# A change to a kernel

A Trainium2 kernel in Tile. Each change is traced through the code before it is run; then its result is given, and at the end why.

## The inputs

From the reference program:

~~~python
D_MODEL = 1024
BATCH = 1
SEQ = 2048
DEPTH = 1
GRID_W = 64
ROPE_THETA = 10000.0
Q_BLOCK = 128
EPS = 1e-6
MLA_HEADS = 8
Q_LORA = 384
KV_LORA = 256
MLA_NOPE = 64
MLA_ROPE = 32
MLA_V = 64
MLA_QK = MLA_NOPE + MLA_ROPE
GQA_HEADS = 8
GQA_KV_HEADS = 2
GQA_HD = 64
IN_SPLITS = (Q_LORA, KV_LORA, MLA_ROPE, GQA_HEADS * GQA_HD, GQA_KV_HEADS * GQA_HD, GQA_KV_HEADS * GQA_HD)
IN_WIDTH = sum(IN_SPLITS)
MLA_OUT = MLA_HEADS * MLA_V
GQA_OUT = GQA_HEADS * GQA_HD
MIX_WIDTH = MLA_OUT + GQA_OUT
D_FF = int(math.ceil((8 * D_MODEL / 3) / 256) * 256)
kernel_name = "hybrid_mla_gqa_axial_encoder_block"
_drawn_inputs = setup_inputs
def setup_inputs(seed: int = 0) -> dict:
    key = jax.random.key(seed)
    ks = jax.random.split(key, 20)
    L = DEPTH
    def w(k, shape, fan_in):
        return jax.random.normal(k, shape, jnp.float32) * (fan_in ** -0.5)
    def gain(k, n):
        return 1.0 + 0.02 * jax.random.normal(k, (L, n), jnp.float32)
    return {
        "x": jax.random.normal(ks[0], (BATCH, SEQ, D_MODEL), jnp.float32),
        "norm1_g": gain(ks[1], D_MODEL),
        "w_in": w(ks[2], (L, D_MODEL, IN_WIDTH), D_MODEL),
        "q_a_norm_g": gain(ks[3], Q_LORA),
        "w_q_b": w(ks[4], (L, Q_LORA, MLA_HEADS * MLA_QK), Q_LORA),
        "kv_a_norm_g": gain(ks[5], KV_LORA),
        "w_kv_b": w(ks[6], (L, KV_LORA, MLA_HEADS * (MLA_NOPE + MLA_V)), KV_LORA),
        "mla_q_norm_g": gain(ks[7], MLA_QK),
        "mla_k_norm_g": gain(ks[8], MLA_QK),
        "gqa_q_norm_g": gain(ks[9], GQA_HD),
        "gqa_k_norm_g": gain(ks[10], GQA_HD),
        "mla_out_norm_g": gain(ks[11], MLA_OUT),
        "gqa_out_norm_g": gain(ks[12], GQA_OUT),
        "w_o": w(ks[13], (L, MIX_WIDTH, D_MODEL), MIX_WIDTH),
        "norm2_g": gain(ks[14], D_MODEL),
        "w_gate": w(ks[15], (L, D_MODEL, D_FF), D_MODEL),
        "w_up": w(ks[16], (L, D_MODEL, D_FF), D_MODEL),
        "w_down": w(ks[17], (L, D_FF, D_MODEL), D_FF),
    }
def setup_inputs(seed=0):
    import zlib
    import numpy as np
    out = dict(_drawn_inputs(seed))
    spreads = {}
    factors = {'q_a_norm_g': 5.767,
     'kv_a_norm_g': 2.945,
     'mla_q_norm_g': 5.577,
     'mla_k_norm_g': 4.836,
     'gqa_q_norm_g': 4.744,
     'gqa_k_norm_g': 4.756,
     'mla_out_norm_g': 5.149,
     'gqa_out_norm_g': 5.424,
     'norm2_g': 5.124}
    for name, (base, spread) in spreads.items():
        noise = np.random.default_rng([zlib.crc32(name.encode()), seed]).standard_normal(out[name].shape)
        drawn = base * np.exp(spread * noise) if base else spread * noise
        out[name] = __import__('jax').numpy.asarray(drawn.astype(out[name].dtype))
    for name, factor in factors.items():
        out[name] = (out[name] * factor).astype(out[name].dtype)
    return out
~~~

## The kernel

This version passes the check below. Parts that the changes do not touch are left out, as marked.

~~~python
import math
from contextlib import ExitStack
import numpy as np
import concourse.bass as bass
import concourse.tile as tile
from concourse import mybir
from concourse.masks import make_identity
from concourse._compat import with_exitstack
F32 = mybir.dt.float32
F32R = mybir.dt.float32r
BF16 = mybir.dt.bfloat16
AF = mybir.ActivationFunctionType
# ... lines 13 to 16 left out
P = 128
S = 2048
NT = S // P
D = 1024
KD = D // P
QL, KVL, ROPE, NOPE, QK, VD = 384, 256, 32, 64, 96, 64
H = 8
HD = 64
GKV = 2
# ... lines 26 to 30 left out
TAB = 2 * HD + 2 * ROPE
VW = 130
CH = 512
NCH = S // CH
def _bc(ap, axis, shape):
    return ap.unsqueeze(axis).to_broadcast(shape)
@with_exitstack
def hybrid_block_kernel(
    ctx: ExitStack,
    tc: tile.TileContext,
    x, norm1_g, w_in, q_a_norm_g, w_q_b, kv_a_norm_g, w_kv_b,
# ... lines 42 to 44 left out
):
# ... lines 46 to 48 left out
    w_in, w_q_b, w_kv_b, w_o = w_in[0], w_q_b[0], w_kv_b[0], w_o[0]
    w_gate, w_up, w_down = w_gate[0], w_up[0], w_down[0]
    dram = ctx.enter_context(tc.tile_pool(name="dram", bufs=1, space=DRAM))
    const = ctx.enter_context(tc.tile_pool(name="const", bufs=1))
    d_qh = dram.tile([H, QK, S], F32, name="d_qh")
    d_ql = dram.tile([H, QK, S], F32, name="d_ql")
    d_kh = dram.tile([H, QK, S], F32, name="d_kh")
    d_kl = dram.tile([H, QK, S], F32, name="d_kl")
    d_gqh = dram.tile([H, HD, S], F32, name="d_gqh")
    d_gql = dram.tile([H, HD, S], F32, name="d_gql")
    d_gkh = dram.tile([GKV, HD, S], F32, name="d_gkh")
    d_gkl = dram.tile([GKV, HD, S], F32, name="d_gkl")
    d_v = dram.tile([H + GKV, P, NT, VW], F32, name="d_v")
    d_one = dram.tile([1, S], F32, name="d_one")
    d_x1 = dram.tile([NT, P, D], F32, name="d_x1")
    d_h = dram.tile([NCH, P, KD, CH], F32, name="d_h")
    d_s = dram.tile([2, 7, P, KD // 2, CH], F32, name="d_s")
# ... lines 66 to 74 left out
    def pst(tag=None):
        uid[0] += 1
        if "a" in pools:
            return pools["a"].tile([P, CH], F32, tag="pa", name=f"pa_{uid[0]}")
        if tag is None:
            tag = TURN[turn[0] % len(TURN)]
            turn[0] += 1
        return pools["b"].tile([P, CH], F32, tag=tag, name=f"{tag}_{uid[0]}", bufs=BANKS[tag])
    def store(dst, src):
        nc.sync.dma_start(dst, src.bitcast(F32))
    def fetch(dst, src):
        nc.sync.dma_start(dst.bitcast(F32), src)
    NG = 23
    C_QA, C_KVA, C_MO, C_GO, C_N2, C_Q, C_K, C_IN = 0, 3, 5, 9, 13, 21, 22, 23
    grow1 = const.tile([KD, P], F32, name="grow1")
    grow = const.tile([NG, P], F32, name="grow")
    gcol = const.tile([P, NG + KD], F32, name="gcol")
    grq = const.tile([P, ROPE], F32, name="grq")
    grk = const.tile([P, ROPE], F32, name="grk")
    ggq = const.tile([P, HD], F32, name="ggq")
    ggk = const.tile([P, HD], F32, name="ggk")
# ... lines 96 to 98 left out
    nc.vector.memset(grow, 1.0)
    def load_gains():
        for g, c, n in ((q_a_norm_g, C_QA, 3), (kv_a_norm_g, C_KVA, 2), (mla_out_norm_g, C_MO, 4),
                        (gqa_out_norm_g, C_GO, 4), (norm2_g, C_N2, 8)):
            nc.sync.dma_start(grow[c:c + n, :], g.rearrange("o (k p) -> (o k) p", p=P))
        nc.sync.dma_start(grow[C_Q:C_Q + 1, 0:NOPE], mla_q_norm_g[:, 0:NOPE])
        nc.sync.dma_start(grow[C_K:C_K + 1, 0:NOPE], mla_k_norm_g[:, 0:NOPE])
        nc.sync.dma_start(grq, mla_q_norm_g[0, NOPE:QK].partition_broadcast(P))
        nc.sync.dma_start(grk, mla_k_norm_g[0, NOPE:QK].partition_broadcast(P))
    small = ctx.enter_context(tc.tile_pool(name="small", bufs=4))
    def rstd(dst, src, n):
# ... lines 110 to 113 left out
        nc.vector.tensor_scalar(out=v, in0=src, scalar1=1.0 / n, scalar2=EPS,
                                op0=ALU.mult, op1=ALU.add)
        nc.scalar.activation(out=t, in_=v, func=AF.Sqrt)
        nc.vector.reciprocal(dst, t)
        nc.vector.tensor_tensor(out=v, in0=v, in1=dst, op=ALU.mult)
        nc.vector.scalar_tensor_tensor(out=t, in0=v, scalar=-0.5, in1=dst, op0=ALU.mult, op1=ALU.mult)
        nc.vector.scalar_tensor_tensor(out=dst, in0=t, scalar=1.5, in1=dst, op0=ALU.add, op1=ALU.mult)
    def split_w(hi, lo, raw, col):
        nc.scalar.activation(out=hi, in_=raw, func=AF.Copy, scale=gcol[:, col:col + 1])
        nc.vector.scalar_tensor_tensor(out=lo, in0=raw, scalar=gcol[:, col:col + 1], in1=hi,
                                       op0=ALU.mult, op1=ALU.subtract)
    def mm3(dst, ah, al, bh, bl, first, last):
        nc.tensor.matmul(dst, ah, bh, start=first, stop=False)
        nc.tensor.matmul(dst, ah, bl, start=False, stop=False)
        nc.tensor.matmul(dst, al, bh, start=False, stop=last)
    def transpose_split(hi, lo, src, n):
        for b0 in range(0, n, 4):
            m = min(4, n - b0)
            tp = pst()
            for j in range(m):
                nc.tensor.transpose(tp[:, j * P:(j + 1) * P], src[:, (b0 + j) * P:(b0 + j + 1) * P], ident)
            hv = hi[:, b0:b0 + m, :].rearrange("p a b -> p (a b)")
            lv = lo[:, b0:b0 + m, :].rearrange("p a b -> p (a b)")
            nc.scalar.copy(hv, tp[:, 0:m * P])
            nc.vector.tensor_tensor(out=lv, in0=tp[:, 0:m * P], in1=hv, op=ALU.subtract)
    a_in, a_rest, a_ps = ExitStack(), ExitStack(), ExitStack()
    awi = a_in.enter_context(tc.tile_pool(name="awi", bufs=1))
    aw = a_rest.enter_context(tc.tile_pool(name="aw", bufs=1, side="right"))
    a1 = a_rest.enter_context(tc.tile_pool(name="a1", bufs=1, side="right"))
    a2 = a_rest.enter_context(tc.tile_pool(name="a2", bufs=2, side="right"))
    pools["a"] = a_ps.enter_context(tc.tile_pool(name="pa", bufs=8, space=PSUM))
    def gain_cols(src, c, n):
        gps = pst()
        nc.tensor.transpose(gps[:, 0:n], src, ident[:n, :n])
        nc.vector.tensor_copy(gcol[:, c:c + n], gps[:, 0:n])
    WIN = 1440
    wih = [awi.tile([P, WIN], F32R, name=f"wih{k}") for k in range(KD)]
    wil = [awi.tile([P, WIN], F32R, name=f"wil{k}") for k in range(KD)]
    wqh = [aw.tile([P, H * QK], F32R, name=f"wqh{k}") for k in range(3)]
# ... lines 153 to 159 stand in the diff
            tag, pool = slots[slot[0] % len(slots)]
            slot[0] += 1
            raw = pool.tile([P, c1 - c0], F32, tag=tag, name=f"raw_{col}_{k}_{c0}")
            nc.sync.dma_start(raw, w[k * P:(k + 1) * P, c0:c1])
            split_w(hi[:, c0:c1], lo[:, c0:c1], raw, col)
    st = {}
    def a_load(t):
        d = st[t] = {}
        d["x"] = xt = a2.tile([P, D], F32, tag="x", name=f"x_{t}")
        nc.sync.dma_start(xt, x[t * P:(t + 1) * P, :])
    def a_tab(t):
# ... lines 171 to 203 stand in the diff
                                     accum_out=ss[:, 3:4])
    def a_scal1(t):
        d = st[t]
        d["r"] = r = a2.tile([P, 8], F32, tag="r", name=f"r_{t}", bufs=3)
        rstd(r[:, 0:1], d["ss"][:, 0:1], D)
        nc.vector.tensor_tensor(out=r[:, 1:2], in0=r[:, 0:1], in1=r[:, 0:1], op=ALU.mult)
        tab = d["tab"]
        for nm, g in (("tq", ggq), ("tk", ggk)):
            d[nm] = tg = a2.tile([P, 2 * HD], F32, tag=nm, name=f"{nm}_{t}")
            nc.gpsimd.tensor_tensor(out=tg[:, 0:HD], in0=tab[:, 0:HD], in1=g, op=ALU.mult)
            tv = tg[:, HD:].rearrange("p (a f n) -> p a f n", a=2, f=2)
            sv = tab[:, HD:2 * HD].rearrange("p (a f n) -> p a f n", a=2, f=2)
            gv = g.rearrange("p (a f n) -> p a f n", a=2, f=2)
            for f in range(2):
                nc.gpsimd.tensor_tensor(out=tv[:, :, f, :], in0=sv[:, :, f, :], in1=gv[:, :, 1 - f, :], op=ALU.mult)
    def a_scal2(t):
        d = st[t]
        ss, r = d["ss"], d["r"]
        nc.vector.tensor_scalar(out=r[:, 2:5], in0=ss[:, 1:4], scalar1=r[:, 1:2], scalar2=None,
                                op0=ALU.mult)
        rstd(r[:, 5:6], r[:, 2:3], QL)
        rstd(r[:, 6:7], r[:, 3:4], KVL)
        nc.vector.tensor_scalar(out=r[:, 5:7], in0=r[:, 5:7], scalar1=r[:, 0:1], scalar2=None,
                                op0=ALU.mult)
        d["r2"] = r2 = a2.tile([P, 2], F32, tag="r2", name=f"r2_{t}", bufs=3)
        nc.vector.tensor_tensor(out=r2, in0=r[:, 5:7], in1=r[:, 5:7], op=ALU.mult)
    def rope(dst, src, cc, sn, nh, dim, nm, eng=None):
        eng = eng or nc.gpsimd
        t1 = a1.tile([P, H, HD], F32, tag="t1", name=f"t1_{nm}")
        t2 = a1.tile([P, H, HD], F32, tag="t2", name=f"t2_{nm}")
        n = dim // 4
        shp = [P, nh, dim]
        eng.tensor_tensor(out=t1[:, 0:nh, 0:dim], in0=src, in1=_bc(cc, 1, shp), op=ALU.mult)
        sv = src.rearrange("p h (a f n) -> p h a f n", a=2, f=2)
        tv = t2[:, 0:nh, 0:dim].rearrange("p h (a f n) -> p h a f n", a=2, f=2)
        nv = sn.rearrange("p (a f n) -> p a f n", a=2, f=2)
        for f in range(2):
            nc.gpsimd.tensor_tensor(out=tv[:, :, :, f, :], in0=sv[:, :, :, 1 - f, :],
                                    in1=_bc(nv[:, :, f, :], 1, [P, nh, 2, n]), op=ALU.mult)
        eng.tensor_tensor(out=dst, in0=t1[:, 0:nh, 0:dim], in1=t2[:, 0:nh, 0:dim], op=ALU.add)
    def head_sums(dst, src, nh, dim, nm):
        junk = a1.tile([P, D], F32, tag="junk", name=f"jh_{nm}")
        jv = junk[:, 0:nh * dim].rearrange("p (h d) -> p h d", d=dim)
        nc.scalar.activation(out=jv, in_=src, func=AF.Square)
        nc.vector.tensor_reduce(out=dst, in_=jv, axis=AX.X, op=ALU.add)
# ... lines 249 to 256 stand in the diff
        head_sums(hs[:, 0:H], qv, H, HD, f"gq{t}")
        head_sums(hs[:, H:H + GKV], kv, GKV, HD, f"gk{t}")
        nc.vector.tensor_scalar(out=hs, in0=hs, scalar1=r[:, 1:2], scalar2=None, op0=ALU.mult)
        rstd(hs, hs, HD)
        nc.vector.tensor_scalar(out=hs, in0=hs, scalar1=r[:, 0:1], scalar2=None, op0=ALU.mult)
        nc.vector.tensor_tensor(out=gqo, in0=qv, in1=_bc(hs[:, 0:H], 2, [P, H, HD]), op=ALU.mult)
# ... lines 263 to 290 stand in the diff
        for j in range(2):
            hsl = slice(j * nh, (j + 1) * nh)
            pt = pst()
            for k in range(3):
                mm3(pt[:, 0:nh * QK], d["ch"][:, k, :], d["cl"][:, k, :],
                    wqh[k][:, j * nh * QK:(j + 1) * nh * QK], wql[k][:, j * nh * QK:(j + 1) * nh * QK],
                    k == 0, k == 2)
            qv = pt[:, 0:nh * QK].rearrange("p (h d) -> p h d", d=QK)
            head_sums(hs[:, 0, hsl], qv, nh, QK, f"q{t}_{j}")
            nc.vector.tensor_scalar(out=hs[:, 0, hsl], in0=hs[:, 0, hsl], scalar1=r2[:, 0:1],
                                    scalar2=None, op0=ALU.mult)
            rstd(hs[:, 0, hsl], hs[:, 0, hsl], QK)
            nc.vector.tensor_scalar(out=hs[:, 0, hsl], in0=hs[:, 0, hsl], scalar1=r[:, 5:6],
# ... lines 304 to 309 stand in the diff
            for k in range(2):
                mm3(pt, d["ch"][:, 3 + k, :], d["cl"][:, 3 + k, :],
                    wkh[k][:, j * CH:(j + 1) * CH], wkl[k][:, j * CH:(j + 1) * CH], k == 0, k == 1)
            kv = pt.rearrange("p (h d) -> p h d", d=P)
            kn, vv = kv[:, :, 0:NOPE], kv[:, :, NOPE:P]
            head_sums(hs[:, 1, hsl], kn, nh, NOPE, f"k{t}_{j}")
            nc.vector.tensor_scalar(out=hs[:, 1, hsl], in0=hs[:, 1, hsl], scalar1=r2[:, 1:2],
                                    scalar2=r[:, 4:5], op0=ALU.mult, op1=ALU.add)
            rstd(hs[:, 1, hsl], hs[:, 1, hsl], QK)
            nc.vector.tensor_scalar(out=rn[:, 0, hsl], in0=hs[:, 1, hsl], scalar1=r[:, 6:7],
                                    scalar2=None, op0=ALU.mult)
            nc.vector.tensor_scalar(out=rn[:, 1, hsl], in0=hs[:, 1, hsl], scalar1=r[:, 0:1],
                                    scalar2=None, op0=ALU.mult)
            nc.vector.tensor_tensor(out=ko[:, hsl, 0:NOPE], in0=kn,
                                    in1=_bc(rn[:, 0, hsl], 2, [P, nh, NOPE]), op=ALU.mult)
            nc.scalar.activation(out=vst[:, hsl, VD:P], in_=vv, func=AF.Copy, scale=r[:, 6:7])
            nc.vector.scalar_tensor_tensor(out=vst[:, hsl, 0:VD], in0=vv, scalar=r[:, 6:7],
# ... lines 327 to 335 stand in the diff
            store(d_v[0:H, :, t, :].rearrange("h p c -> p h c"), vst[:, 0:H])
    def a_t4m(t, which="qk"):
        d = st.pop(t) if which[-1] == "k" else st[t]
        tok = slice(t * P, (t + 1) * P)
        for nm, src, col, dh, dl in (("q", d["qo"], C_Q, d_qh, d_ql), ("k", d["ko"], C_K, d_kh, d_kl)):
            if nm not in which:
                continue
            hi = a1.tile([QK, H, P], F32R, tag=f"{nm}st0", name=f"{nm}sh_{t}")
            lo = a1.tile([QK, H, P], F32R, tag=f"{nm}st1", name=f"{nm}sl_{t}")
            g = gcol[0:QK, col:col + 1]
            for b0 in range(0, H, 4):
                tp = pst()
                for j in range(4):
                    nc.tensor.transpose(tp[0:QK, j * P:(j + 1) * P], src[:, b0 + j, :], ident)
                hv = hi[:, b0:b0 + 4, :].rearrange("p a b -> p (a b)")
                lv = lo[:, b0:b0 + 4, :].rearrange("p a b -> p (a b)")
                nc.scalar.activation(out=hv, in_=tp[0:QK, :], func=AF.Copy, scale=g)
                nc.vector.scalar_tensor_tensor(out=lv, in0=tp[0:QK, :], scalar=g, in1=hv,
                                               op0=ALU.mult, op1=ALU.subtract)
            store(dh[:, :, tok].rearrange("h p s -> p h s"), hi)
            store(dl[:, :, tok].rearrange("h p s -> p h s"), lo)
    def a_t4g(t):
        d = st[t]
        tok = slice(t * P, (t + 1) * P)
        hi = a1.tile([P, 5, P], F32R, tag="gst0", name=f"gsh_{t}")
        lo = a1.tile([P, 5, P], F32R, tag="gst1", name=f"gsl_{t}")
        tp = pst()
        gq = d["gqo"].rearrange("p h d -> p (h d)")
        for j in range(4):
            nc.tensor.transpose(tp[:, j * P:(j + 1) * P], gq[:, j * P:(j + 1) * P], ident)
        nc.scalar.copy(hi[:, 0:4, :].rearrange("p a b -> p (a b)"), tp)
        nc.vector.tensor_tensor(out=lo[:, 0:4, :].rearrange("p a b -> p (a b)"), in0=tp,
                                in1=hi[:, 0:4, :].rearrange("p a b -> p (a b)"), op=ALU.subtract)
        tk = pst()
        nc.tensor.transpose(tk[:, 0:P], d["gko"].rearrange("p h d -> p (h d)"), ident)
        nc.scalar.copy(hi[:, 4, :], tk[:, 0:P])
        nc.vector.tensor_tensor(out=lo[:, 4, :], in0=tk[:, 0:P], in1=hi[:, 4, :], op=ALU.subtract)
        for tl, dq, dk in ((hi, d_gqh, d_gkh), (lo, d_gql, d_gkl)):
# ... lines 374 to 419 stand in the diff
    bs = b_stack.enter_context(tc.tile_pool(name="bs", reuse_waits="tile", bufs=2))
    UN = NT // 2
    QHB, QLB = 3, 2
    EXB, PHB, PLB = 3, 5, 6
    AHEAD = 24
    EARLY = 12
    HEADAT = 12
    GQA = dict(
        S=-1.6, E=-0.05, C=0.6, B=1.2, Cq=0.85, Bp=1.9, A=1.4, M=1.7, R=0.65, Sh=1.6, Sc=1.9, px=5.45,
        py=7.45, X=0.6, Y=0.75, Z=0.7, T=3.6, D=1.49,
        dx=[0.0, -0.5, -0.5, -0.5, -0.3, 0.0, -0.3, -0.6, -0.6, -0.35, -0.35, -0.35, -0.35, 0.4, 0.4, -0.1],
        dy=[0.6, 0.55, 0.35, 0.35, 0.35, 0.35, 0.35, 0.35, 0.35, 0.35, 0.1, 0.1, 0.1, 0.1, 0.1, 0.1],
        sums=[3, 4])
    MLA = dict(
        S=-1.75, E=-0.05, C=0.7, B=1.4, Cq=0.8, Bp=1.4, A=1.35, M=-4.1, R=0.5, Sh=1.6, Sc=1.2, px=5.9,
        py=7.35, X=1.0, Y=1.1, Z=0.75, T=3.85, D=2.1,
# ... lines 436 to 440 left out
    TOTAL = CHUNKS * NT
    WOAT = (TOTAL - 60, TOTAL - 40, TOTAL + 2, TOTAL + 4)
    heads, shared, late, late_v = {}, {}, [], []
    def load_head(n):
        h = ORDER[n]
        hd = heads[n] = {"mla": h < H, "col": h * VD}
        todo = []
        if h < H:
            hd["kh"] = kh = op.tile([QK + 1, S], F32R, tag="op0", name=f"kh_{h}")
            hd["kl"] = kl = op.tile([QK, S], F32R, tag="op1", name=f"kl_{h}")
            todo += [(kh[0:QK, :], d_kh[h]), (kl, d_kl[h])]
            one = kh[QK:QK + 1, :]
            vi = h
        else:
            g = h - H
            vi = H + g // (H // GKV)
# ... lines 457 to 459 left out
            else:
                hd["kk"] = kk = op.tile([P, S], F32R, tag="op0", name=f"kk_{h}")
                hd["k1"] = k1 = op.tile([HD + 1, S], F32R, tag="op1", name=f"k1_{h}")
                e = vi - H
                todo += [(kk[0:HD, :], d_gkh[e]), (kk[HD:P, :], d_gkl[e]), (k1[0:HD, :], d_gkh[e])]
                one = k1[HD:HD + 1, :]
        if n == 0:
            cut = S - 2 * P
            for dst, src in todo:
                fetch(dst[:, 0:cut], src[:, 0:cut])
            late.extend((dst[:, cut:S], src[:, cut:S]) for dst, src in todo)
        else:
            for dst, src in todo:
                fetch(dst, src)
        if one is not None:
            fetch(one, d_one)
            hd["v"] = v = op.tile([P, NT, VW], F32R, tag="opv", name=f"v_{h}")
            if n == 0:
                late_v.append((v, d_v[vi]))
            else:
                fetch(v, d_v[vi])
# ... lines 481 to 483 left out
    def load_q(u, lo):
        n, c = divmod(u, NCH)
        h = ORDER[n]
        cs = slice(c * CH, (c + 1) * CH)
        if lo:
            ql = bs.tile([QK, CH], F32R, tag="ql", name=f"ql_{u}", bufs=QLB)
# ... lines 490 to 492 left out
            else:
                fetch(ql[0:HD, :], d_gql[h - H, :, cs])
        else:
            qh = bs.tile([P, CH], F32R, tag="qh", name=f"qh_{u}", bufs=QHB)
            qs[u, 0] = qh
            if h < H:
                fetch(qh[0:QK, :], d_qh[h, :, cs])
            else:
                fetch(qh[0:HD, :], d_gqh[h - H, :, cs])
                fetch(qh[HD:P, :], d_gqh[h - H, :, cs])
# ... lines 503 to 511 left out
    def block(m):
        u, r = divmod(m, NT)
        return (u, r % 4, r // 4) if u == 0 else (u, r // 4, r % 4)
    def max_mm(m):
        u, qt, kc = block(m)
        hd = heads[u // NCH]
        if m % NT == 0:
# ... lines 519 to 521 left out
        qt_ = slice(qt * P, (qt + 1) * P)
        ks = slice(kc * CH, (kc + 1) * CH)
        pms[m] = pm = pst("mx")
        if hd["mla"]:
            nc.tensor.matmul(pm, qh[0:QK, qt_], hd["kh"][0:QK, ks], start=True, stop=True)
        else:
            nc.tensor.matmul(pm, qh[:, qt_], hd["kk"][:, ks], start=True, stop=True)
# ... lines 529 to 534 left out
    def shift_mm(u):
        pcs[u] = pc = pst("mx")
        nc.tensor.transpose(pc[0:4, 0:P], cms.pop(u)[1], ident)
    def shift_row(u):
        cr = bs.tile([4, P], F32R, tag="cr", name=f"cr_{u}")
        nc.scalar.activation(out=cr, in_=pcs.pop(u)[0:4, 0:P], func=AF.Copy, scale=-1.0)
        dst = qs[u, 0][QK:QK + 1, :] if mla(u) else qs[u, 1][HD:HD + 1, :]
        nc.scalar.dma_start(dst.bitcast(F32).rearrange("o (a b) -> o a b", a=4), cr.bitcast(F32))
    def score(g):
        u, kt = divmod(g, NT)
        hd = heads[u // NCH]
        qh, ql = qs[u, 0], qs[u, 1]
        ks = slice(kt * P, (kt + 1) * P)
        scs[g] = ps = pst("sc")
        if hd["mla"]:
            nc.tensor.matmul(ps, hd["kh"][0:QK, ks], ql, start=True, stop=False)
            nc.tensor.matmul(ps, hd["kl"][:, ks], qh[0:QK, :], start=False, stop=False)
            nc.tensor.matmul(ps, hd["kh"][:, ks], qh[0:QK + 1, :], start=False, stop=True)
        else:
            nc.tensor.matmul(ps, hd["kk"][:, ks], qh, start=True, stop=False)
            nc.tensor.matmul(ps, hd["k1"][:, ks], ql[0:HD + 1, :], start=False, stop=True)
    def expo(g):
# ... lines 557 to 562 left out
        nc.scalar.activation(out=out, in_=scs.pop(g) if row_sum(i) else out, func=AF.Exp,
                             scale=(QK if mla(g // NT) else HD) ** -0.5)
    def part(tiles, tag, i, bufs):
        if i not in tiles:
            tiles[i] = bw.tile([P, 2, CH], F32R, tag=tag, name=f"{tag}_{i}", bufs=bufs)
        return tiles[i]
    def high(g):
        i, e = divmod(g, 2)
        nc.scalar.copy(part(phs, "ph", i, PHB)[:, e], scs[g])
    def low(g):
        i, e = divmod(g, 2)
        nc.vector.tensor_tensor(out=part(pls, "pl", i, PLB)[:, e], in0=scs.pop(g), in1=phs[i][:, e],
                                op=ALU.subtract)
    def high_unit(i):
        nc.scalar.copy(part(phs, "ph", i, PHB), exs[i])
    def low_unit(i):
        nc.gpsimd.tensor_tensor(out=part(pls, "pl", i, PLB), in0=exs.pop(i), in1=phs[i], op=ALU.subtract)
    def add(i):
# ... lines 581 to 584 left out
        elif isinstance(accs[u], tuple):
# ... lines 586 to 591 left out
        if all(row_sum(k) for k in range(i + 1, (u + 1) * UN)):
            acc = accs[u][0]
            nc.gpsimd.tensor_tensor(out=acc[:, 0], in0=acc[:, 0], in1=acc[:, 1], op=ALU.add)
    def pv_high(g):
        u, kt = divmod(g, NT)
        if kt == 0:
            pxs[u] = pst("px")
        v = heads[u // NCH]["v"]
        nc.tensor.matmul(pxs[u], v[:, kt, 0:P], phs[g // 2][:, g % 2], start=kt == 0, stop=kt == NT - 1)
    def pv_low(g):
        u, kt = divmod(g, NT)
        i, e = divmod(g, 2)
        if kt == 0:
            pys[u] = pst("py")
        v, py = heads[u // NCH]["v"], pys[u][0:VD + 1, :]
        if row_sum(i):
            nc.tensor.matmul(py, tail1, phs[i][:, e], start=False, stop=False)
        nc.tensor.matmul(py, v[:, kt, VD:P + 1], pls[i][:, e], start=kt == 0, stop=kt == NT - 1)
# ... lines 610 to 620 left out
    def out_mm(u):
        o65 = o65s.pop(u)
        acc = accs.pop(u)[0]
        pts[u] = pt = pst("mx")
        pv = pt.rearrange("p (a b) -> p a b", b=P)
        for j in range(4):
            js = slice(j * P, (j + 1) * P)
            nc.tensor.transpose(pv[:, j, 0:VD + 1], o65[:, js], ident[0:VD + 1, 0:VD + 1])
            nc.tensor.matmul(pv[:, j, VD + 2:VD + 3], acc[:, 0, js], ones, start=True, stop=True)
    def out_div(u):
# ... lines 631 to 637 left out
        nc.vector.tensor_tensor(out=o_sb[c][:, :, col:col + VD], in0=pv[:, :, 0:VD],
                                in1=rd.to_broadcast([P, 4, VD]), op=ALU.mult)
    wo = []
    raws = {}
    def load_wo(k):
        raws[k] = raw = (bw if k < 4 else cw).tile([P, D], F32, tag="ex" if k < 4 else "raw", name=f"wr_{k}",
                                                   bufs=EXB if k < 4 else 2)
        nc.sync.dma_start(raw, w_o[k * P:(k + 1) * P, :])
    def split_wo(k):
        wt = (op if k < 4 else gp).tile([P, 2, D], F32R, tag=f"op{k % 2}", name=f"wo_{k}")
        wo.append(wt)
        split_w(wt[:, 0], wt[:, 1], raws.pop(k), C_MO + k)
    cst = {}
    def c_mix(t):
        d = cst[t] = {}
        ms = op.tile([P, 2, KD, P], F32R, tag="opv", name=f"ms_{t}")
        d["mh"], d["ml"] = ms[:, 0], ms[:, 1]
        transpose_split(d["mh"], d["ml"], o_sb[t // 4][:, t % 4, :], KD)
    t = NT - 1
    load_head(0)
    for u in range(QHB - 1):
# ... lines 659 to 670 stand in the diff
    a_ps.close()
    del pools["a"]
    pools["b"] = ctx.enter_context(tc.tile_pool(name="pb", reuse_waits="tile", bufs=1, space=PSUM))
    a_t4m(t)
    a_rest.close()
    os_ = ctx.enter_context(tc.tile_pool(name="os", reuse_waits="tile", bufs=4, side="right"))
    o_sb = [os_.tile([P, 4, D], F32, tag="o", name=f"o_{c}") for c in range(NCH)]
    b0 = b_stack.enter_context(tc.tile_pool(name="b0", reuse_waits="tile", bufs=1))
    bw = b_stack.enter_context(tc.tile_pool(name="bw", reuse_waits="tile", bufs=2))
    ones = b0.tile([P, 1], F32, name="ones")
    nc.gpsimd.memset(ones, 1.0)
    tail1 = b0.tile([P, VD + 1], F32R, name="tail1")
    nc.gpsimd.memset(tail1[:, 0:VD].bitcast(F32), 0.0)
    nc.gpsimd.memset(tail1[:, VD:VD + 1].bitcast(F32), 1.0)
    xs_ = [b0.tile([VD + 1, CH], F32, name=f"xs{i}") for i in range(2)]
# ... lines 686 to 688 left out
    def at(key, fn, *args):
        key = max(key, latest.get(fn, key))
        latest[fn] = key
        ops.append((key, len(ops), fn, args))
        return key
    for g in range(TOTAL):
        u, kt = divmod(g, NT)
# ... lines 696 to 703 left out
        elif g % 2 == 1:
# ... lines 705 to 708 left out
        if kt == NT - 1:
# ... lines 710 to 713 left out
            at(k + q["D"], out_div, u)
    for m in range(EARLY, TOTAL):
        u = m // NT
# ... lines 717 to 720 left out
        if m % NT == NT - 1:
            k = at(k + q["Sh"], shift_mm, u)
            at(k + q["Sc"], shift_row, u)
    for n in range(1, len(ORDER)):
        at((n - 1) * NCH * NT + HEADAT if n > 1 else -99, load_head, n)
    for u in range(CHUNKS):
        if u >= QHB - 1:
            at(NT * (u - QHB + 1) + 1.2, load_q, u, 0)
        if u >= QLB - 1:
            at(NT * (u - QLB + 1) + 1.2, load_q, u, 1)
# ... lines 731 to 733 left out
    ops.sort(key=lambda o: (round(o[0], 4), o[1]))
    engines = mybir.EngineType
    with tc.manual_schedule(engines={engines.PE, engines.Activation, engines.DVE, engines.Pool}):
        for _, _, fn, args in ops:
# ... lines 738 to 741 left out
    HK = KD // 2
# ... lines 743 to 754 left out
    def load_h(T):
        for kh in range(2):
            hraw[T, kh] = hr = os_.tile([P, HK, 2, CH], F32, tag="o", name=f"hr_{T}_{kh}")
# ... lines 758 to 760 left out
    def token_sum(T, i, q):
        early[i] = acc = fw.tile([P, CH], F32, tag="ss", name=f"ss_{T}_{i}_{q}")
        block_sum(nc.gpsimd, acc, RSUM[i], lambda blk: hraw[T, blk // 2][:, q, blk % 2, :], early)
        nc.sync.dma_start(d_s[T, i - 1, :, q, :], acc)
    fw = ctx.enter_context(tc.tile_pool(name="fw", reuse_waits="tile", bufs=2, side="right"))
    cw = c_stack.enter_context(tc.tile_pool(name="cw", reuse_waits="tile", bufs=2))
    for k in range(4, KD):
        load_wo(k)
        split_wo(k)
    with tc.tile_pool(name="c1", reuse_waits="tile", bufs=1) as c1:
        gn2 = c1.tile([P, D], F32, name="gn2")
        nc.sync.dma_start(gn2, norm2_g[0].partition_broadcast(P))
        def c_stat(t):
            d = cst[t]
            o = o_sb[t // 4][:, t % 4, :]
            d["ss"] = ss = c1.tile([P, 4], F32, tag="css", name=f"css_{t}", bufs=4)
            junk = c1.tile([P, CH], F32, tag="cj", name=f"cj_{t}")
            for g in range(2):
                nc.scalar.activation(out=junk, in_=o[:, g * CH:(g + 1) * CH], func=AF.Square,
                                     accum_out=ss[:, g:g + 1])
            rstd(ss[:, 0:2], ss[:, 0:2], CH)
            d["x1"] = c1.tile([P, D], F32, tag="x1", name=f"x1_{t}", bufs=2)
            nc.sync.dma_start(d["x1"], x[t * P:(t + 1) * P, :])
        def c_proj(t):
            d = cst[t]
            x1, ss = d["x1"], d["ss"]
            for g in range(2):
                for n in range(2):
                    cs = slice(n * CH, (n + 1) * CH)
                    pt = pst()
                    for k in range(4 * g, 4 * g + 4):
                        mm3(pt, d["mh"][:, k, :], d["ml"][:, k, :], wo[k][:, 0, cs], wo[k][:, 1, cs],
                            k == 4 * g, k == 4 * g + 3)
                    nc.vector.scalar_tensor_tensor(out=x1[:, cs], in0=pt, scalar=ss[:, g:g + 1], in1=x1[:, cs],
                                                   op0=ALU.mult, op1=ALU.add)
            nc.sync.dma_start(d_x1[t], x1)
            h2 = o_sb[t // 4][:, t % 4, :]
            nc.scalar.activation(out=h2, in_=x1, func=AF.Square, accum_out=ss[:, 2:3])
            rstd(ss[:, 3:4], ss[:, 2:3], D)
            nc.vector.scalar_tensor_tensor(out=h2, in0=x1, scalar=ss[:, 3:4], in1=gn2,
                                           op0=ALU.mult, op1=ALU.mult)
            d["h2"] = h2
        def c_h2(t):
            d = cst.pop(t)
            hs = fw.tile([P, KD, P], F32, tag="hs", name=f"hs_{t}", bufs=1)
            for b0 in (0, 4):
                tp = pst()
                for j in range(4):
                    nc.tensor.transpose(tp[:, j * P:(j + 1) * P], d["h2"][:, (b0 + j) * P:(b0 + j + 1) * P], ident)
                nc.scalar.copy(hs[:, b0:b0 + 4, :].rearrange("p a b -> p (a b)"), tp)
            b, o = divmod(t * P, CH)
            nc.sync.dma_start(d_h[b, :, :, o:o + P], hs)
        c_stat(0)
        for t in range(NT):
            if t + 1 < NT:
# ... lines 816 to 820 left out
            if t == NT // 2:
                load_h(0)
            elif t > NT // 2 and t - NT // 2 - 1 < HK:
                for i in (5, 6, 4, 7):
                    token_sum(0, i, t - NT // 2 - 1)
    c_stack.close()
    cp = ctx.enter_context(tc.tile_pool(name="cp", reuse_waits="tile", bufs=11, side="right"))
    with tc.tile_pool(name="gu", reuse_waits="tile", bufs=1) as gu:
        bop, raws, cs = {}, {}, {}
        def tokens_operand(T, i):
# ... lines 831 to 837 left out
            st_ = os_.tile([P, HK, CH], F32, tag="o", name=f"hs_{T}_{i}")
# ... lines 839 to 845 left out
        def load_gu(j, nm, T):
            w = w_gate if nm == "g" else w_up
            raws[nm] = raw = fw.tile([P, 2, KD, P], F32, tag="raw", name=f"r{nm}_{T}_{j}")
# ... lines 849 to 852 left out
        def product(T, j, nm, i):
            raw = raws[nm]
            def block(blk):
                return raw[:, blk // 2, (blk % 2) * HK:(blk % 2 + 1) * HK, :]
            eng = nc.gpsimd if nm == "g" else nc.vector
            ah = fw.tile([P, HK, P], F32R, tag="ah", name=f"ah_{nm}{T}_{j}_{i}", bufs=5)
# ... lines 859 to 876 left out
            def c(n):
                if (nm, n) not in cs:
                    cs[nm, n] = cp.tile([P, CH], F32, tag="c", name=f"c{nm}_{T}_{j}_{n}")
# ... lines 880 to 921 left out
            early[i] = acc = fw.tile([P, CH], F32, tag="ss", name=f"ws_{k}_{i}")
# ... lines 923 to 926 left out
        for half, ks in zip(asides, (range(HALF), range(HALF, NP))):
# ... lines 928 to 960 left out
    with tc.tile_pool(name="dg", reuse_waits="tile", bufs=6) as dg:
# ... lines 962 to 1067 left out
~~~

## The check

Each version is built for the chip and then run in the instruction-level simulator with its race detector on. The run must end, and the outputs must be finite and agree with the reference within bounds. A version can fail by a data race, a semaphore race, a deadlock, NaN or inf, wrong values, a read of memory that it has not written, or a refusal by the build. The simulator fills memory that was never written with NaN and refuses most reads of bytes that still belong to an earlier tile. Tile gives a tile its slot at its first write; tiles of one tag take their slots in the order in which the code first writes them, while other ready work may be reordered; a deadlock over slots is found when the kernel is built.

## Change 1, to the kernel above

~~~diff
--- before.py
+++ after.py
@@ -153,7 +153,7 @@
     wql = [aw.tile([P, H * QK], F32R, name=f"wql{k}") for k in range(3)]
     wkh = [aw.tile([P, H * P], F32R, name=f"wkh{k}") for k in range(2)]
     wkl = [aw.tile([P, H * P], F32R, name=f"wkl{k}") for k in range(2)]
-    slots = (("stg", a2), ("qst0", a1), ("stg", a2), ("qst1", a1), ("kst0", a1), ("kst1", a1))
+    slots = [("stg", a2), ("stg", a2), ("qst0", a1), ("qst1", a1), ("kst0", a1), ("kst1", a1)]
     slot = [0]
     def load_w(w, k, cuts, hi, lo, col):
         for c0, c1 in cuts:
@@ -171,33 +171,40 @@
         d = st[t]
         d["tab"] = tab = a2.tile([P, TAB], F32, tag="tab", name=f"tab_{t}", bufs=3)
         nc.sync.dma_start(tab, rope_tab[t * P:(t + 1) * P, :])
-    def a_t1(t):
+    def a_t1(t, part):
         d = st[t]
-        d["ss"] = ss = a2.tile([P, 4], F32, tag="ss", name=f"ss_{t}", bufs=3)
-        junk = a1.tile([P, D], F32, tag="junk", name=f"jx_{t}")
-        nc.scalar.activation(out=junk, in_=d["x"], func=AF.Square, accum_out=ss[:, 0:1])
-        d["xh"] = a1.tile([P, KD, P], F32R, tag="xh", name=f"xh_{t}", bufs=2)
-        d["xl"] = a1.tile([P, KD, P], F32R, tag="xl", name=f"xl_{t}", bufs=2)
-        transpose_split(d["xh"], d["xl"], d["x"], KD)
+        if part == 0:
+            d["ss"] = ss = a2.tile([P, 4], F32, tag="ss", name=f"ss_{t}", bufs=3)
+            junk = a1.tile([P, D], F32, tag="junk", name=f"jx_{t}")
+            nc.scalar.activation(out=junk, in_=d["x"], func=AF.Square, accum_out=ss[:, 0:1])
+            d["xh"] = a1.tile([P, KD, P], F32R, tag="xh", name=f"xh_{t}", bufs=2)
+            d["xl"] = a1.tile([P, KD, P], F32R, tag="xl", name=f"xl_{t}", bufs=2)
+        ks = slice(4 * part, 4 * part + 4)
+        transpose_split(d["xh"][:, ks], d["xl"][:, ks], d["x"][:, 4 * part * P:(4 * part + 4) * P], 4)
     P_GQA = (("pg", 672, 512), ("pv", 1184, 256))
     P_MLA = (("pc", 0, 384), ("pk", 384, 288))
-    def a_p(t, chunks):
-        d = st[t]
-        ss = d["ss"]
-        for nm, c0, n in chunks:
-            d[nm] = pt = pst()
-            for k in range(KD):
-                mm3(pt[:, 0:n], d["xh"][:, k, :], d["xl"][:, k, :],
-                    wih[k][:, c0:c0 + n], wil[k][:, c0:c0 + n], k == 0, k == KD - 1)
+    def a_p(ts, chunks):
+        for t in ts:
+            for nm, c0, n in chunks:
+                st[t][nm] = pst()
+        todo = [(k, t, c) for t in ts for c in chunks for k in range(KD)]
+        if len(ts) > 1:
+            todo.sort(key=lambda e: e[0])
+        for k, t, (nm, c0, n) in todo:
+            d = st[t]
+            mm3(d[nm][:, 0:n], d["xh"][:, k, :], d["xl"][:, k, :],
+                wih[k][:, c0:c0 + n], wil[k][:, c0:c0 + n], k == 0, k == KD - 1)
+            if k < KD - 1 or nm not in ("pc", "pk"):
+                continue
+            ss, pt = d["ss"], d[nm]
+            junk = a1.tile([P, D], F32, tag="junk", name=f"j{nm}_{t}")
             if nm == "pc":
                 d["craw"] = craw = a2.tile([P, 672], F32, tag="craw", name=f"craw_{t}")
                 nc.vector.tensor_copy(craw[:, 0:384], pt[:, 0:384])
-                junk = a1.tile([P, D], F32, tag="junk", name=f"jc_{t}")
                 nc.scalar.activation(out=junk[:, 0:QL], in_=pt[:, 0:QL], func=AF.Square,
                                      accum_out=ss[:, 1:2])
-            elif nm == "pk":
-                nc.vector.tensor_copy(craw[:, 384:672], pt[:, 0:288])
-                junk = a1.tile([P, D], F32, tag="junk", name=f"jk_{t}")
+            else:
+                nc.vector.tensor_copy(d["craw"][:, 384:672], pt[:, 0:288])
                 nc.scalar.activation(out=junk[:, 0:KVL], in_=pt[:, 0:KVL], func=AF.Square,
                                      accum_out=ss[:, 2:3])
                 nc.scalar.activation(out=junk[:, KVL:288], in_=pt[:, KVL:288], func=AF.Square,
@@ -249,8 +256,8 @@
     def a_gqa(t, eng=None):
         d = st[t]
         r = d["r"]
-        d["gqo"] = gqo = a1.tile([P, H, HD], F32, tag="gqo", name=f"gqo_{t}")
-        d["gko"] = gko = a1.tile([P, GKV, HD], F32, tag="gko", name=f"gko_{t}")
+        d["gqo"] = gqo = a1.tile([P, H, HD], F32, tag="gqo", name=f"gqo_{t}", bufs=2)
+        d["gko"] = gko = a1.tile([P, GKV, HD], F32, tag="gko", name=f"gko_{t}", bufs=2)
         hs = a2.tile([P, H + GKV], F32, tag="hs", name=f"hs_{t}")
         qv = d["pg"].rearrange("p (h d) -> p h d", d=HD)
         kv = d["pv"][:, 0:P].rearrange("p (h d) -> p h d", d=HD)
@@ -263,28 +270,30 @@
         nc.vector.tensor_tensor(out=gko, in0=kv, in1=_bc(hs[:, H:H + GKV], 2, [P, GKV, HD]), op=ALU.mult)
         rope(gko, gko, d["tk"][:, 0:HD], d["tk"][:, HD:], GKV, HD, f"gk{t}", eng)
         rope(gqo, gqo, d["tq"][:, 0:HD], d["tq"][:, HD:], H, HD, f"gq{t}", eng)
+    def a_gv(t):
+        d = st[t]
+        r = d["r"]
         d["vst"] = vst = a2.tile([P, H + GKV, VW], F32R, tag="stg", name=f"vst_{t}")
         nc.gpsimd.memset(vst[:, :, P:VW].bitcast(F32), 1.0)
         gv = d["pv"][:, P:2 * P].rearrange("p (h d) -> p h d", d=VD)
         nc.scalar.activation(out=vst[:, H:, VD:P], in_=gv, func=AF.Copy, scale=r[:, 0:1])
         nc.vector.scalar_tensor_tensor(out=vst[:, H:, 0:VD], in0=gv, scalar=r[:, 0:1],
                                        in1=vst[:, H:, VD:P], op0=ALU.mult, op1=ALU.subtract)
-        if t == NT - 1:
-            store(d_v[H:, :, t, :].rearrange("h p c -> p h c"), vst[:, H:])
     def a_t3(t):
         d = st[t]
         d["ch"] = a1.tile([P, 5, P], F32R, tag="ch", name=f"ch_{t}")
         d["cl"] = a1.tile([P, 5, P], F32R, tag="cl", name=f"cl_{t}")
         transpose_split(d["ch"], d["cl"], d["craw"], 5)
-    def a_qkv(t):
+    def a_q(t):
         d = st[t]
-        tab, r, r2, vst = d["tab"], d["r"], d["r2"], d["vst"]
+        tab, r, r2 = d["tab"], d["r"], d["r2"]
         cc, sn = tab[:, 2 * HD:2 * HD + ROPE], tab[:, 2 * HD + ROPE:TAB]
         d["qo"] = qo = a1.tile([P, H, QK], F32, tag="qo", name=f"qo_{t}")
         d["ko"] = ko = a1.tile([P, H, QK], F32, tag="ko", name=f"ko_{t}")
         hs = a2.tile([P, 2, H], F32, tag="hm", name=f"hm_{t}")
         rn = a2.tile([P, 2, H], F32, tag="rn", name=f"rn_{t}")
-        kp = a2.tile([P, 1, ROPE], F32, tag="kp", name=f"kp_{t}")
+        d["hm"], d["rn"] = hs, rn
+        d["kp"] = kp = a2.tile([P, 1, ROPE], F32, tag="kp", name=f"kp_{t}")
         nc.gpsimd.tensor_tensor(out=kp[:, 0, :], in0=d["craw"][:, 640:672], in1=grk, op=ALU.mult)
         rope(kp, kp, cc, sn, 1, ROPE, f"kp{t}")
         nh = H // 2
@@ -304,6 +313,13 @@
                                     scalar2=None, op0=ALU.mult)
             nc.vector.tensor_tensor(out=qo[:, hsl, :], in0=qv, in1=_bc(hs[:, 0, hsl], 2, [P, nh, QK]),
                                     op=ALU.mult)
+        nc.gpsimd.tensor_tensor(out=qo[:, :, NOPE:QK], in0=qo[:, :, NOPE:QK],
+                                in1=_bc(grq, 1, [P, H, ROPE]), op=ALU.mult)
+        rope(qo[:, :, NOPE:QK], qo[:, :, NOPE:QK], cc, sn, H, ROPE, f"q{t}")
+    def a_kv(t):
+        d = st[t]
+        r, r2, vst, hs, rn, kp, ko = (d[nm] for nm in ("r", "r2", "vst", "hm", "rn", "kp", "ko"))
+        nh = H // 2
         for j in range(2):
             hsl = slice(j * nh, (j + 1) * nh)
             pt = pst()
@@ -327,9 +343,6 @@
                                            in1=vst[:, hsl, VD:P], op0=ALU.mult, op1=ALU.subtract)
         nc.gpsimd.tensor_tensor(out=ko[:, :, NOPE:QK], in0=kp.to_broadcast([P, H, ROPE]),
                                 in1=_bc(rn[:, 1, :], 2, [P, H, ROPE]), op=ALU.mult)
-        nc.gpsimd.tensor_tensor(out=qo[:, :, NOPE:QK], in0=qo[:, :, NOPE:QK],
-                                in1=_bc(grq, 1, [P, H, ROPE]), op=ALU.mult)
-        rope(qo[:, :, NOPE:QK], qo[:, :, NOPE:QK], cc, sn, H, ROPE, f"q{t}")
         if t < NT - 1:
             store(d_v[:, :, t, :].rearrange("h p c -> p h c"), vst)
         else:
@@ -374,46 +387,91 @@
             for e in range(2):
                 store(dq[e::2, :, tok].rearrange("h p s -> p h s"), tl[e * HD:(e + 1) * HD, 0:4, :])
                 store(dk[e, :, tok], tl[e * HD:(e + 1) * HD, 4, :])
+    def a_next(t):
+        if t < NT:
+            a_load(t)
+            a_tab(t)
+    def load_in(ks, cut):
+        for k in ks:
+            load_w(w_in, k, (cut,), wih[k], wil[k], C_IN + k)
+    CUT_GQA, CUT_MLA = (672, WIN), (0, 672)
     a_load(0)
-    a_t1(0)
+    for part in range(2):
+        a_t1(0, part)
     gain_cols(grow1, C_IN, KD)
-    for k in range(KD):
-        load_w(w_in, k, ((672, WIN),), wih[k], wil[k], C_IN + k)
-    a_tab(0)
-    a_scal1(0)
+    load_in((0,), CUT_GQA)
     a_load(1)
-    for k in range(KD):
-        load_w(w_in, k, ((0, 672),), wih[k], wil[k], C_IN + k)
+    load_in((1,), CUT_GQA)
+    for part in range(2):
+        a_t1(1, part)
+    load_in(range(2, KD), CUT_GQA)
+    for t in range(2):
+        a_tab(t)
+        a_scal1(t)
+    a_p((0, 1), P_GQA)
+    load_in(range(KD), CUT_MLA)
     load_gains()
-    a_tab(1)
     one = a1.tile([1, D], F32, tag="junk", name="one")
     nc.gpsimd.memset(one, 1.0)
     for e in range(2):
         nc.scalar.dma_start(d_one[:, e * D:(e + 1) * D], one)
-    for t in range(NT):
-        a_p(t, P_GQA)
-        a_gqa(t, nc.vector if t == NT - 1 else None)
-        if t > 0:
-            a_qkv(t - 1)
-        a_p(t, P_MLA)
-        if t == 0:
-            gain_cols(grow, 0, NG)
-            for k in range(3):
-                load_w(w_q_b, k, ((0, H * QK),), wqh[k], wql[k], C_QA + k)
-            for k in range(2):
-                load_w(w_kv_b, k, ((0, H * P),), wkh[k], wkl[k], C_KVA + k)
+    for t in range(2):
+        a_gqa(t)
+        a_gv(t)
+    a_next(2)
+    a_p((0, 1), P_MLA)
+    gain_cols(grow, 0, NG)
+    del slots[:2]
+    for k in range(3):
+        load_w(w_q_b, k, ((0, H * QK),), wqh[k], wql[k], C_QA + k)
+    for k in range(2):
+        load_w(w_kv_b, k, ((0, H * P),), wkh[k], wkl[k], C_KVA + k)
+    for t in range(2):
         a_scal2(t)
-        if t == NT - 1:
-            break
-        a_t1(t + 1)
-        a_scal1(t + 1)
-        if t + 2 < NT:
-            a_load(t + 2)
-            a_tab(t + 2)
-        a_t3(t)
-        if t > 0:
-            a_t4m(t - 1)
         a_t4g(t)
+    a_t1(2, 0)
+    a_t3(0)
+    a_t1(2, 1)
+    a_scal1(2)
+    a_q(0)
+    a_kv(0)
+    a_t4m(0, "q")
+    LAST = NT - 1
+    for t in range(2, LAST):
+        a_next(t + 1)
+        a_p((t,), P_GQA[:1])
+        a_t3(t - 1)
+        a_t4m(t - 2, "k")
+        a_p((t,), P_GQA[1:])
+        a_gqa(t)
+        a_gv(t)
+        a_t1(t + 1, 0)
+        if t == LAST - 1:
+            a_t1(LAST, 1)
+            a_scal1(LAST)
+            a_p((LAST,), P_GQA)
+            a_gqa(LAST)
+        a_q(t - 1)
+        if t < LAST - 1:
+            a_t1(t + 1, 1)
+            a_scal1(t + 1)
+        a_kv(t - 1)
+        a_p((t,), P_MLA[:1])
+        a_t4g(t)
+        a_p((t,), P_MLA[1:])
+        a_scal2(t)
+        a_t4m(t - 1, "q")
+    a_t3(LAST - 1)
+    a_p((LAST,), P_MLA[:1])
+    a_t4g(LAST)
+    a_t4m(LAST - 2, "k")
+    a_gv(LAST)
+    store(d_v[H:, :, LAST, :].rearrange("h p c -> p h c"), st[LAST]["vst"][:, H:])
+    a_p((LAST,), P_MLA[1:])
+    a_scal2(LAST)
+    a_q(LAST - 1)
+    a_kv(LAST - 1)
+    a_t3(LAST)
     a_in.close()
     c_stack, b_stack = ExitStack(), ExitStack()
     op = c_stack.enter_context(tc.tile_pool(name="op", reuse_waits="tile", bufs=2))
@@ -659,12 +717,11 @@
         load_q(u, 0)
     for u in range(QLB - 1):
         load_q(u, 1)
-    a_t4g(t)
-    a_t4m(t - 1)
-    a_t3(t)
     for dst, src in late + late_v:
         fetch(dst, src)
-    a_qkv(t)
+    a_q(t)
+    a_t4m(t - 1)
+    a_kv(t)
     for m in range(EARLY):
         max_mm(m)
         max_reduce(m)
~~~

### Trace

1. Hunks in order.
- H1: `slots` becomes a list, "stg" (a2, 2 slots) twice in front.
- H2: `a_t1` splits into two parts of 4 blocks; `a_p` takes several token tiles, calls `pst()` (tag "pa", 8 banks) up front, sorts by k for two tiles; reads `d["craw"]`.
- H3: "gqo", "gko" get `bufs=2`.
- H4: `a_gv` takes the `vst` part ("stg"); the LAST store of `d_v[H:]` leaves; `a_qkv` becomes `a_q`, keeping `hm`, `rn`, `kp`.
- H5, H6: the rope of `qo` moves into `a_q`; `a_kv` begins.
- H7: new driver: two-tile prologue, `del slots[:2]`, loop t=2..14, tail.
- H8: after `load_head(0)`: late fetches, `a_q(15)`, `a_t4m(14)`, `a_kv(15)`.

2. Shapes. `d["xh"][:, ks]` is [P,4,P], the source 512 columns, n=4: one `tp`, columns 0:512. The stable sort keeps k=0 first per tile with `start` true, each group in its own bank. At k=7 "pc" precedes "pk", so `d["craw"]` exists.

3. "stg" in the prologue. `load_w` calls 0..7 are GQA, 8..15 MLA; index mod 6 in {0,1} gives "stg": 0,1,6,7,12,13. Each raw is freed by `split_w`, which needs only `gcol[:, C_IN+k]`. `vst_0`, `vst_1` then hold both slots. After `del slots[:2]` indices 16..20 mod 4 give qst0, qst1, kst0, kst1, qst0, so no weight needed by `a_kv(0)` waits on `vst_0`. That line breaks the cycle.

4. "stg" in the loop. `vst_t` needs `vst_{t-2}` stored; `a_kv(t-2)` ran in trip t-1 (`a_kv(0)` in the prologue). In the tail `a_gv(15)` needs `vst_13`, stored by `a_kv(13)` in trip 14. `pv_15` holds a bank until then.

5. PSUM, prologue. `a_p((0,1), P_GQA)` holds 4 banks: pg0, pv0, pg1, pv1. They are freed by `a_gqa`/`a_gv`, which need `r`, `tq`, `tk` and "stg", none behind a later bank. `a_p((0,1), P_MLA)` takes the other 4; pc/pk are freed by copy and Square. `gps` of `gain_cols(grow, ...)` waits for any of these. No holder depends on a later tile.

6. PSUM, trip 14. Long holders are pg14, pv14, pg15, pv15. pg15 is freed by the `gqo_15` multiply. With two slots `gqo_15` needs `gqo_13` released: `a_t4g(13)` is in trip 13. `gqo_14` is read by `a_t4g(14)`, later in trip 14, and holds the other slot. Two slots suffice; pv15 alone stays, leaving 7.

7. Single-slot tags. "ch": `a_t3(t-1)` in trip t needs `a_q(t-2)`, `a_kv(t-2)`, both in trip t-1; tail `a_t3(14)` follows `a_kv(13)`, `a_t3(15)` follows `a_kv(14)`. "qo": `a_q(t-1)` needs `a_t4m(t-2,"q")`, end of trip t-1. "ko": first written in `a_kv(t-1)`, needs `a_t4m(t-2,"k")`, earlier in trip t. Tail: `a_t4m(13,"k")` precedes `a_kv(14)`; `a_t4m(13,"q")` ended trip 14, before `a_q(14)`.

8. The last hunk. `a_q(14)` in the tail writes `qo_14`. No `a_t4m(14,"q")` follows it: the loop's last is `a_t4m(13,"q")`. Then
`a_q(t)` with t=15, followed by `a_t4m(t - 1)`.
`qo = a1.tile([P, H, QK], F32, tag="qo", ...)` has one slot (`a1` is `bufs=1`). `qo_15` needs `qo_14` released, and its readers are the transposes of `a_t4m(14)`, written later in the code. Is that a cycle? Tile may reorder ready work. `a_t4m(14)` needs `qo_14`, `ko_14`, tags "qst0/1", "kst0/1" (free after tile 13's stores) and "pa" banks. Its `tp` tiles come in tag order after the two `pt` tiles of `a_q(15)`. Those two need `ch_15` (written by `a_t3(15)` after `a_kv(14)`) and hold 2 banks until `qo_15` is written. `max_mm` comes later. Six banks remain, so `tp` gets a slot, `qo_14` is released, and `qo_15` follows. On slots alone this resolves, provided DVE's blocked `qo` multiply is deferred: PE transposes are the only readers of `qo_14`, and they need nothing from DVE when a bank is free. Even in strict order PE runs `pt` j=0, `pt` j=1, two q transposes groups, 4 banks; banks of earlier tiles are freed by earlier instructions. The `rstd` scratch in `small` (bufs=4) and "junk" are freed by instructions ahead of the blocked one for j=0. No cycle.

9. DRAM order in that hunk. `for dst, src in late + late_v: fetch(dst, src)` now stands before `a_t4m(14)`; the passing code called `a_t4m(t - 1)` first. `cut = S - 2*P = 1792`, so `late` covers columns 1792:2048, tiles 14 and 15. Which tensors? For n=0, `h = ORDER[0]`, whose definition is left out. For an MLA head, `d_kh` tile 15 is stored only by `a_t4m(t)` after `a_ps.close()`, later than the late fetch in both versions, so the passing code would read unwritten bytes. Likewise `late_v` reads all of `d_v[vi]`, and `d_v[0:H, :, 15]` is stored in `a_qkv(15)` after the fetch, while `d_v[H:]` has its own early store. Head 0 is therefore GQA: `d_gkh`, `d_gkl`, `d_v[8 or 9]`.

10. Writers of those. `a_t4g(14)` is in trip 14 and `a_t4g(LAST)` in the tail, both before `load_head(0)`. `d_v[H:]` tile 14 comes from `a_kv(14)` in the tail (14 < 15, whole `vst`), tile 15 from the explicit `store(d_v[H:, :, LAST, :]...)` after `a_gv(LAST)`. `load_q` for u=0,1 reads GQA q columns 0:1024. All written first. MLA q/k stores: q 0 prologue, q 1..13 and k 0..12 in the loop, k 13 tail, 14 and 15 by the full calls. Complete.

11. `st` lifetimes. `a_t4m(t-2,"k")` pops an entry after its last use; `a_t4m(14)` pops 14 after `a_kv(14)`. `a_kv(15)` finds `hm`, `rn`, `kp`, `ko` from `a_q(15)`; `ko_15` is first written after `a_t4m(14)`.

12. Multi-slot tags. "x" (2): `a_next(t+1)` needs `x_{t-1}`, read in trip t-2. "xh" (2): `a_t1(t+1)` needs `xh_{t-1}`, last read by `a_p` MLA in trip t-1; trip 14's `xh_15` joins `xh_14`. "tab" (3): `tab_{t+1}` needs `tab_{t-2}`, last read in `a_q(t-2)`, trip t-1. "r" (3): `r_{t+1}` needs `r_{t-2}`, read by `a_kv(t-2)`; in trip 14 `r_13`, `r_14`, `r_15` are live, exactly three. "ss" likewise. "tq"/"tk" (2): t+1 needs `a_gqa(t-1)`. "craw" (2): `craw_t` needs `a_q(t-2)`; tail `craw_15` needs `craw_13`, done. "hm", "rn", "kp", "r2": released one trip earlier.

13. Gains. `a_scal1` reads `ggq`, `ggk`, which `load_gains` does not load; their loads and `grow1`'s lie in lines left out above. `grow`, `grq`, `grk` load before `gain_cols(grow...)` and `a_q(0)`. `rope` on `qo` follows both halves j=0,1.

14. Space. Growth is 2048 + 512 = 2560 bytes per partition; "stg" stays sized by `vst` (5200 bytes), qst/kst at 4096 cover raws of up to 4096. The total cannot be formed from the printed lines.

15. Weighing. No unwritten read, wrong index or slot cycle was found. The riskiest place is `a_q(15)` before `a_t4m(14)` on the single "qo" slot, closed by `pools["a"]` with `bufs=8` leaving banks for the transposes that release `qo_14`. A deadlock report there ranks first among residual risks, SBUF space second. The forecast is a pass.

Verdict before the run: it passes the check (chance of passing: 66 in 100).

### Result

The version passed the check.

## Why change 1 passed

A near version deadlocked:

~~~text
DeadlockException: Deadlock detected!
Tile raw_2_2_0_602 (needed by I-603, InstDMACopy from kernel.py::163) is waiting for a slot of tag 'stg' of pool 'a2' (bufs=2); all of that tag's slots are held by vst_0_430, vst_1_467.
Tile tab_3_883 (needed by I-884, InstDMACopy from kernel.py::173) is waiting for a slot of tag 'tab' of pool 'a2' (bufs=3); all of that tag's slots are held by tab_0_212, tab_1_232, tab_2_473.
Tile x_5_1667 (needed by I-1668, InstDMACopy from kernel.py::169) is waiting for a slot of tag 'x' of pool 'a2' (bufs=2); all of that tag's slots are held by x_3_881, x_4_1274.
[cut]
~~~

From that version to this one:

~~~diff
--- before.py
+++ after.py
@@ -154,5 +154,5 @@
     wkh = [aw.tile([P, H * P], F32R, name=f"wkh{k}") for k in range(2)]
     wkl = [aw.tile([P, H * P], F32R, name=f"wkl{k}") for k in range(2)]
-    slots = (("stg", a2), ("qst0", a1), ("stg", a2), ("qst1", a1), ("kst0", a1), ("kst1", a1))
+    slots = [("stg", a2), ("stg", a2), ("qst0", a1), ("qst1", a1), ("kst0", a1), ("kst1", a1)]
     slot = [0]
     def load_w(w, k, cuts, hi, lo, col):
@@ -422,4 +422,5 @@
     a_p((0, 1), P_MLA)
     gain_cols(grow, 0, NG)
+    del slots[:2]
     for k in range(3):
         load_w(w_q_b, k, ((0, H * QK),), wqh[k], wql[k], C_QA + k)
~~~

The weak place is tag "stg" (pool `a2`, two slots), shared by `vst` and the `raw` tiles of `load_w`. The rule comes from the code and the message: a tile whose tag has every slot held waits for a release, so that release must not depend on it.

The new prologue runs `a_gv` for tiles 0 and 1 before `w_q_b` and `w_kv_b` load. Sixteen `w_in` loads leave `slot[0]` at 16. With the near version's six-entry tuple, 16..20 give kst0, kst1, stg, qst0, stg. Index 18 is `w_q_b` at k=2, the `raw_2_2_0_602` of the message, behind `vst_0_430` and `vst_1_467`. `vst_0` is released by the store in `a_kv(0)`, whose matmuls need `wkh[1]`, staged at index 20, again "stg". That is the cycle. `tab_3_883` follows, since `a_q(0)` needs `wqh[2]` before it releases `tab_0`; `x_5_1667` is likely a further knock-on. Tile found this while building, so nothing reached a chip.

The list form puts both "stg" entries first, and `del slots[:2]` removes them: 16..20 mod 4 give qst0, qst1, kst0, kst1, qst0. The list without the `del` would put 18 and 19 on "stg" (not run). The original kernel was safe with the tuple because only `vst_0` was live at those loads, leaving one slot.

The trace in hindsight. Step 3 decided it, with the right indices and line. Step 15 ranked "qo" as riskiest; the near run failed on "stg".

False steps:
- Step 8: "PE transposes are the only readers of `qo_14`". The `grq` multiply and `rope` in `a_q(14)` also read it; the transposes are its last readers.
- Step 12: "released one trip earlier". `hm`, `rn`, `kp` (two slots) of tile t-1 and `r2_t` (three slots) reuse the slot of tile t-3, released by `a_kv(t-3)` in trip t-2, two trips earlier.
- Step 12: "ss" is not like "r". The last reader of `ss_{t-2}` is `a_scal2(t-2)`, not `a_kv(t-2)`, and `ss_13` is last read in trip 13, so trip 14 needs only `ss_14` and `ss_15`.

Step 9 inferred `ORDER[0]`, step 13 rested on left-out loads, step 8 on Tile's reordering, and step 14 formed no total. The pass settles the "qo" slot, the space and the late fetches for build and simulator.

To carry over. When a reordering keeps more long-lived tiles of a tag alive at once, recount which later tiles a rotating index maps to that tag. Where the long-lived tiles hold every slot of the tag, check that none of those later tiles is needed, directly or through a later tile of the same tag, by the work that releases the holders.
